# A change to a kernel

A Trainium2 kernel in raw Bass. Each change is traced through the code before it is run; then its result is given, and at the end why.

## The inputs

From the reference program:

~~~python
D_MODEL = 1024
BATCH = 1
SEQ = 512
DEPTH = 1
CHUNK = 64
EPS = 1e-6
FFN_DIM = 2816
GLA_HEADS = 4
GLA_DK = D_MODEL // 2
GLA_DV = D_MODEL
GLA_HK = GLA_DK // GLA_HEADS
GLA_HV = GLA_DV // GLA_HEADS
GLA_GK_RANK = 16
GLA_GATE_NORM = 16.0
SSM_D_INNER = 2 * D_MODEL
SSM_HEADDIM = 64
SSM_HEADS = SSM_D_INNER // SSM_HEADDIM
SSM_GROUPS = 8
SSM_HPG = SSM_HEADS // SSM_GROUPS
SSM_DSTATE = 128
SSM_CONV = 4
SSM_CONV_DIM = SSM_D_INNER + 2 * SSM_GROUPS * SSM_DSTATE
ATT_HEADS = 16
ATT_HD = D_MODEL // ATT_HEADS
ATT_W = ATT_HEADS * ATT_HD
ATT_LEFT_CHUNKS = 8
ATT_MAX_REL = 256
N_BRANCH = 3
IN_SIZES = (GLA_DK, GLA_DK, GLA_DV, GLA_DV, GLA_GK_RANK, SSM_D_INNER, SSM_CONV_DIM, SSM_HEADS, ATT_W, ATT_W, ATT_W, N_BRANCH * D_MODEL)
N_IN = sum(IN_SIZES)
kernel_name = 'hybrid_gla_ssd_chunkattn_macaron'
F32 = jnp.float32
~~~

The reference program's inputs, by name, type and shape:

~~~text
x: float32 [1, 512, 1024]
ffn1_norm: float32 [1, 1024]
ffn1_w_gate: float32 [1, 1024, 2816]
ffn1_w_up: float32 [1, 1024, 2816]
ffn1_w_down: float32 [1, 2816, 1024]
mix_norm: float32 [1, 1024]
w_in: float32 [1, 1024, 15408]
gla_w_gk: float32 [1, 16, 512]
gla_b_gk: float32 [1, 512]
gla_norm: float32 [1, 256]
ssm_conv_w: float32 [1, 4, 4096]
ssm_conv_b: float32 [1, 4096]
ssm_dt_bias: float32 [1, 32]
ssm_A_log: float32 [1, 32]
ssm_D: float32 [1, 32]
ssm_norm: float32 [1, 2048]
attn_rel_bias: float32 [1, 513, 16]
gate_bias: float32 [1, 3072]
w_branch_gla: float32 [1, 1024, 1024]
w_branch_ssm: float32 [1, 2048, 1024]
w_branch_attn: float32 [1, 1024, 1024]
w_out: float32 [1, 1024, 1024]
ffn2_norm: float32 [1, 1024]
ffn2_w_gate: float32 [1, 1024, 2816]
ffn2_w_up: float32 [1, 1024, 2816]
ffn2_w_down: float32 [1, 2816, 1024]
final_norm: float32 [1024]
~~~

## The kernel

This version passes the check below. Parts that the changes do not touch are left out, as marked.

~~~python
from contextlib import ExitStack
import numpy as np
import concourse.bass as bass
from concourse import mybir
F32 = mybir.dt.float32
F32R = mybir.dt.float32r
ALU = mybir.AluOpType
ACT = mybir.ActivationFunctionType
P = 128
T = 512
D = 1024
KT = D // P
FFN = 2816
FT = FFN // P
TT = T // P
CH = 64
NCH = T // CH
HG = 4
NG = 8
HPG = 4
# ... lines 21 to 33 left out
N_SMALL = N_DOWN1 + 3 * KT
N_SSM = N_SMALL + 1
# ... lines 36 to 75 left out
ROUND = {
    "scalar": {
        "conv_begun": 4, "conv_tanh": 4, "x_copied": 1, "b_copied": 1, "decay_exp": 1, "z_tanh": 2,
        "ssm_squares": 4, "ssm_scaled_act": 2, "ssm_hi": 2,
        "gla_exp": 1, "gla_kt_copied": 1, "gla_r_tanh": 2, "gla_squares": 4, "gla_hi": 2,
        "att_qk_hi": 4, "att_p": 4, "att_pt_a": 4, "att_hi": 2,
# ... lines 82 to 93 stand in the diff
        "gla_a_done": 1, "gla_kt_turned": 1, "gla_u_done": 2, "gla_o_done": 1, "gla_turned": 1,
        "att_s": 2, "att_s_mid": 2, "att_turned": 4, "att_pv": 2,
    },
}
PER = {name: k for sems in ROUND.values() for name, k in sems.items()}
def after(name, r, j=0):
    return PER[name] * (r + 1) + j + 1
def last(name, r):
    return PER[name] * (r + 1) + PER[name] if not isinstance(r, int) or r >= 0 else PER[name]
def build(nc, a, out):
    ctx = ExitStack()
    with ctx:
        def sb(name, shape, dt=F32, stack=None):
            return (stack or ctx).enter_context(nc.sbuf_tensor(name, shape, dt))
        h = sb("h", [P, KT, T])
        r = ExitStack()
        UH = sb("UH", [P, KT, T], F32R, r)
        UL = sb("UL", [P, KT, T], F32R, r)
        r.close()
        r = ExitStack()
        GH = sb("GH", [P, KT, T], F32R, r)
        GL = sb("GL", [P, KT, T], F32R, r)
# ... lines 116 to 126 stand in the diff
        WH01 = sb("WH01", [P, 2 * SLAB + TM_LATER], F32R)
        causal = sb("causal", [P, CH])
        half_gate_bias = sb("half_gate_bias", [P, 3 * KT])
# ... lines 130 to 136 left out
        ggrp = sb("ggrp", [P, 8])
# ... lines 138 to 155 left out
        gsc = sb("gsc", [P, 24, HPG])
# ... lines 157 to 167 left out
        early.close()
# ... lines 169 to 171 left out
        r = ExitStack()
# ... lines 173 to 175 left out
        HL = sb("HL", [P, FT, T], F32R, r)
        hid = sb("hid", [P, RING, T], F32, r)
        r.close()
        NH = sb("NH", [P, KT, T], F32R)
# ... lines 180 to 187 stand in the diff
        w.close()
        SL = sb("SL", [P, 2 * NG, T], F32R, r)
        w = ExitStack()
        XT = sb("XT", [P, 2, T], F32, w)
        BT = sb("BT", [P, T], F32, w)
        CT = sb("CT", [P, T], F32, w)
# ... lines 194 to 196 left out
        prep = ExitStack()
        dtv = sb("dtv", [P, T], F32, prep)
        dtw = sb("dtw", [P, 6, P], F32, prep)
        prep.close()
        XDT = sb("XDT", [P, TT, 256], F32, w)
        XTE = sb("XTE", [P, TT, 256], F32, w)
# ... lines 203 to 205 left out
        XD = sb("XD", [P, TT, 256], F32, w)
# ... lines 207 to 214 left out
        Y = sb("Y", [P, TT, 256], F32, w)
# ... lines 216 to 262 left out
        G = ctx.enter_context(nc.psum_tensor("G", [P, 3, T], F32))
        I01 = ctx.enter_context(nc.psum_tensor("I01", [P, 2 * T], F32))
        I2 = ctx.enter_context(nc.psum_tensor("I2", [P, T], F32))
        I34 = ctx.enter_context(nc.psum_tensor("I34", [P, 2 * T], F32))
        kept_rows = nc.dram_tensor("kept_rows", (2, TT * HS, CH), F32, kind="Internal").ap()
        sems = {}
        def sem(name):
            sems[name] = ctx.enter_context(nc.semaphore(name))
            return sems[name]
        slab_landed = [sem(f"slab_landed{s}") for s in range(RING)]
        split_hi, split_lo, slab_done = sem("split_hi"), sem("split_lo"), sem("slab_done")
        g_free = [sem(f"g_free{s}") for s in range(3)]
        gate_scaled, gate_ready, gate_rms, hid_ready, hh_ready, hl_ready = (
            sem("gate_scaled"), sem("gate_ready"), sem("gate_rms"), sem("hid_ready"), sem("hh_ready"), sem("hl_ready"))
        h_updated, squared, acc_updated = sem("h_updated"), sem("squared"), sem("acc_updated")
        acc_clear = sem("acc_clear")
        norm_sums, norm_var, norm_rstd, norm_bc = (
            sem("norm_sums"), sem("norm_var"), sem("norm_rstd"), sem("norm_bc"))
        ut_ready, uh_ready, ul_ready = sem("ut_ready"), sem("uh_ready"), sem("ul_ready")
        rms_ready, raw_taps, z_scaled, z_gated = (
            sem("rms_ready"), sem("raw_taps"), sem("z_scaled"), sem("z_gated"))
        x_landed = [sem(f"x_landed{m}") for m in range(KT)]
        first_landed, first_hi, first_lo, second_hi = (
            sem("first_landed"), sem("first_hi"), sem("first_lo"), sem("second_hi"))
# ... lines 287 to 293 stand in the diff
        dt_act, dt_dve, dt_pe = sem("dt_act"), sem("dt_dve"), sem("dt_pe")
        rows_turned, rows_copied, rows_kept, rows_landed, decay_bounded = (
            sem("rows_turned"), sem("rows_copied"), sem("rows_kept"), sem("rows_landed"), sem("decay_bounded"))
        gk_act, gk_dve, gk_pe, gk_pool = sem("gk_act"), sem("gk_dve"), sem("gk_pe"), sem("gk_pool")
        bias_landed = [sem(f"bias_landed{s}") for s in range(2)]
        bias_masked = sem("bias_masked")
        taps = sem("taps")
        for group in ROUND.values():
            for name in group:
                sem(name)
        def inc(ins, name):
            return ins.then_inc(sems[name], 1)
# ... lines 306 to 330 left out
        def _(sp):
# ... lines 332 to 336 left out
            sp.dma_start(cst[:, 0:C_CONV], a["cst"][:, 0:C_CONV]).then_inc(cst_landed, 16)
            cut = FIRST_PIECE * P
            sp.dma_start(RAW[:, 0, 0:cut], slabs[0, :, 0:cut]).then_inc(first_landed, 16)
            sp.dma_start(RAW[:, 0, cut:SLAB], slabs[0, :, cut:SLAB]).then_inc(slab_landed[0], 16)
            for m in range(X_BY_ACT, KT):
                sp.dma_start(h[:, m, :], a["x"][:, m, :]).then_inc(x_landed[m], 16)
            load(At(1))
            sp.wait_ge(x_landed[KT - 1], 16)
            load(At(2))
            sp.dma_start(cst[:, C_CONV:], a["cst"][:, C_CONV:]).then_inc(cst_rest, 16)
            sp.wait_ge(consts, N_CONSTS)
            for k in range(3):
                sp.dma_start(wgk_raw[32 * k:32 * k + 16, :], a["wgk"]).then_inc(wgk_landed, 16)
            def next_load(n):
                sp.wait_ge(split_lo, n.value - (RING - 1))
                load(n)
            def move_x(g):
# ... lines 354 to 361 stand in the diff
                    next_load(At(n))
                with sp.Fori(whole, end // RING) as i:
                    for j in range(RING):
                        next_load(At(j, i, RING))
                for n in range(end // RING * RING, end):
# ... lines 367 to 391 stand in the diff
                sp.dma_start(out[:, m:m + 2, HALVES[0]], h[:, m:m + 2, HALVES[0]]).then_inc(stored, 16)
            for m in range(1, KT, 2):
                sp.wait_ge(out_ready, KT + m + 1)
                sp.dma_start(out[:, m, HALVES[1]], h[:, m, HALVES[1]]).then_inc(stored, 16)
        @block.gpsimd
        def _(pool):
# ... lines 398 to 423 left out
                cols = slice(2 * half_no, 2 * half_no + 2)
                nc.gpsimd.tensor_tensor(rstd4[:, cols], var4[:, cols], minus_half[:, cols], ALU.pow).then_inc(norm_rstd, 1)
# ... lines 426 to 431 stand in the diff
                pool.wait_ge(sems["ssm_scaled_act"], last("ssm_scaled_act", g - 1))
                inc(nc.gpsimd.tensor_tensor(var4[:, 0:TT], ss4[:], four_eps[:], ALU.add), "ssm_var")
                pool.wait_ge(sems["ssm_var"], after("ssm_var", g))
                inc(nc.gpsimd.tensor_tensor(rstd4[:, 0:TT], var4[:, 0:TT], minus_half[:, 0:TT], ALU.pow), "ssm_rstd")
            def gla(hd):
                pool.wait_ge(sems["gla_var"], after("gla_var", hd))
                inc(nc.gpsimd.tensor_tensor(rstd4[:, 0:TT], var4[:, 0:TT], minus_half[:, 0:TT], ALU.pow), "gla_rstd")
            def ffn(f):
# ... lines 440 to 443 left out
                with pool.Fori(0, FT // 3) as i:
# ... lines 445 to 450 left out
            nc.gpsimd.tensor_tensor(WGK[32:64, :], wgk_raw[32:64, :], WGK[32:64, :].bitcast(F32),
                                    ALU.subtract).then_inc(wgk_split, 1)
# ... lines 453 to 462 stand in the diff
            for hd in range(HG - 1):
                gla(hd)
# ... lines 465 to 474 left out
        def _(pe):
# ... lines 476 to 542 left out
            def tm_tile(n, wn, j, thirds=range(3), source=(NH, NL)):
                if j == 0 and thirds[0] == 0:
                    need_hi(n)
                dst = G[:, (wn + j // 2).slot, (j % 2) * 256:(j % 2 + 1) * 256]
# ... lines 547 to 593 left out
            def last_half(half_no, steps):
                n0 = N_DOWN2 + 3 * (KT - 1)
                dst = (I01[:, T:T + 256], I34[:, 0:256])[half_no]
# ... lines 597 to 610 left out
            def ffn(f):
# ... lines 612 to 648 left out
                def down(m, t, c, n):
# ... lines 650 to 653 left out
                    blocks(I01[:, t * T:(t + 1) * T], n, *DOWN_K[c], HH, HL, c == 0, c == 2).then_inc(slab_done, 1)
# ... lines 655 to 687 left out
            def ssm_turn(g):
                pe.wait_ge(sems["conv_done"], last("conv_done", g))
                pe.wait_ge(sems["ssm_y"], last("ssm_y", g - 1))
# ... lines 691 to 699 left out
            def ssm_cb_u(g):
# ... lines 701 to 705 left out
                pe.wait_ge(sems["xte_ready"], after("xte_ready", g))
                pe.wait_ge(sems["xdt_ready"], after("xdt_ready", g))
                pe.wait_ge(sems["x_copied"], after("x_copied", g))
# ... lines 709 to 712 left out
                pe.wait_ge(sems["ssm_y"], after("ssm_y", g - 1, 0))
# ... lines 714 to 724 left out
            def ssm_inter(g):
                pe.wait_ge(sems["ssm_chain"], last("ssm_chain", g))
                for c in range(NCH):
                    if c == NCH - 2:
                        pe.wait_ge(sems["m_ready"], after("m_ready", g))
# ... lines 730 to 811 left out
            pe.wait_ge(sems["ssm_lo"], last("ssm_lo", 3))
# ... lines 813 to 819 left out
            need_slab(n + 4)
            pe.wait_ge(sems["ssm_lo"], last("ssm_lo", NG - 2))
            output_part(n + 4, wn + 1, KT, 2 * KT - 2, SH, SL, False, False)
# ... lines 823 to 829 stand in the diff
                dst = (I01[:, 0:T], I01[:, T:], I34[:, 0:T], I34[:, T:])[hd]
                ins = mm(dst, WGK[:, hd * P:(hd + 1) * P], LR[:], start=True, stop=True)
            ins.then_inc(gk_pe, 1)
            output_part(n + 4, wn + 1, 2 * KT - 2, 2 * KT, SH, SL, False, True, KT - 2)
            output_part(n + 5, wn + 3, 2 * KT - 2, 2 * KT, SH, SL, False, True, KT - 2)
            with pe.Fori(0, 2) as i:
# ... lines 836 to 989 left out
        def _(act):
# ... lines 991 to 997 left out
            A = nc.scalar.activation
# ... lines 999 to 1005 left out
            def raw_hi(m, stage):
# ... lines 1007 to 1011 left out
                A(UH[:, bass.ds(m, 1), :].rearrange("p a t -> p (a t)"), h[:, bass.ds(m, 1), :].rearrange("p a t -> p (a t)"),
                  ACT.Copy, scale=cst[:, bass.ds((C_N1, C_NM, C_N2)[k] + m, 1)]).then_inc(uh_ready, 1)
            def square(m, k, slot, wait=True):
# ... lines 1015 to 1019 left out
                A(sq[:, slot, :], h[:, bass.ds(m, 1), :].rearrange("p a t -> p (a t)"), ACT.Square).then_inc(squared, 1)
# ... lines 1021 to 1025 left out
            def ffn(f):
# ... lines 1027 to 1029 left out
                def tile(ft, n, t, weights=True):
# ... lines 1031 to 1033 left out
                    A(hid[:, t, :], hid[:, t, :], ACT.Silu).then_inc(gate_ready, 1)
# ... lines 1035 to 1050 left out
                def down(m, n, t):
# ... lines 1052 to 1061 left out
                    if f and isinstance(m, int) and m == KT - 1:
                        act.wait_ge(acc_updated, 8 * 3 + m + 1)
                        for half_no in range(2):
                            act.wait_ge(h_updated, RES0 + 16 + KT + half_no)
                            cols = HALVES[half_no]
                            A(sq[:, t, cols], h[:, m, cols], ACT.Square).then_inc(squared, 1)
# ... lines 1068 to 1074 left out
            def dt_exp():
                act.wait_ge(cst_rest, 16)
                act.wait_ge(dt_dve, DT_ABS)
                A(dtw[:, 2, :], dtw[:, 1, :], ACT.Exp, scale=-1.0).then_inc(dt_act, 1)
                A(minus_a[:], cst[:, C_ALOG:C_ALOG + HS], ACT.Exp).then_inc(dt_act, 1)
# ... lines 1080 to 1091 left out
            def decays_bound(g):
                act.wait_ge(sems["seg_ready"], after("seg_ready", g))
                A(M[:], M[:], ACT.Relu, scale=-1.0).then_inc(decay_bounded, 1)
# ... lines 1095 to 1097 left out
            def decay_exps():
                act.wait_ge(dt_pe, 2)
                flat = SC[:].rearrange("p r h -> p (r h)")
                nc.scalar.copy(flat[:, 24 * HS:28 * HS], I34[:, 0:128]).then_inc(dt_act, 1)
                A(flat[:, 12 * HS:16 * HS], I34[:, 0:128], ACT.Exp).then_inc(dt_act, 1)
                A(flat[:, 8 * HS:12 * HS], I34[:, 128:256], ACT.Exp).then_inc(dt_act, 1)
                for odd, src in enumerate((I34[:, 256:384], I34[:, T:T + 128])):
                    A(SC[:, 16 + odd:24:2, :], src.rearrange("p (c h) -> p c h", h=HS), ACT.Exp).then_inc(dt_act, 1)
            def conv_begin(p, t, n, wn, weights=True):
# ... lines 1107 to 1112 left out
                act.wait_ge(sems["conv_done"], after("conv_done", p, t - 2))
# ... lines 1114 to 1123 left out
            def raw_z(n, wn):
                act.wait_ge(slab_done, n.value + 2)
                act.wait_ge(norm_rstd, 2)
                for j in range(TT):
                    bank = (wn + j // 2).slot
                    ins = A(ZS[:, j, :], G[:, bank, (j % 2) * 256:(j % 2 + 1) * 256], ACT.Copy, scale=rstd4[:, j:j + 1])
# ... lines 1130 to 1133 left out
            def z_tanh(p, n, wn):
                act.wait_ge(slab_done, n.value + 2)
                act.wait_ge(sems["conv_done"], last("conv_done", p))
                for s in range(2):
                    inc(A(TH[:, s, :], G[:, (wn + s).slot, :], ACT.Tanh, scale=0.5), "z_tanh")
                hi(n + 3)
            def ssm_copy_exp(g, n=None):
# ... lines 1141 to 1155 stand in the diff
                act.wait_ge(sems["u_done"], last("u_done", g - 1))
                inc(nc.scalar.copy(BK[:].rearrange("p j c -> p (j c)"), I2[:]), "b_copied")
                if n is not None:
                    hi(n)
            def squares(src, dump, dst, name, g, scale=1.0):
                for j in range(TT):
                    act.wait_ge(sems[name], after(name, g, j - 1))
                    inc(A(dump[:], src(j), ACT.Square, scale=scale, accum_out=dst[:, j:j + 1]), name)
            def ssm_squares(g):
                act.wait_ge(sems["ssm_y"], last("ssm_y", g))
                act.wait_ge(sems["ssm_chain"], last("ssm_chain", g))
                squares(lambda j: Y[:, j, :], ssm_dump, ss4, "ssm_squares", g, 1.0 / 16)
            def ssm_scale(g):
                act.wait_ge(sems["ssm_rstd"], last("ssm_rstd", g))
# ... lines 1170 to 1176 left out
            ssm_norm_cols = [ggrp[:, f:f + 1] for f in range(2)]
            gla_norm_cols = [cst[:, C_GN + f:C_GN + f + 1] for f in range(2)]
            def gate_tanh(wn, slot, n, col):
                act.wait_ge(slab_done, n.value + 1)
                A(gate_th[:, slot, :], G[:, wn.slot, :], ACT.Tanh, bias=half_gate_bias[:, bass.ds(col, 1)],
                  scale=0.5).then_inc(g_free[wn.slot], 1)
# ... lines 1183 to 1212 left out
            def ssm_first():
# ... lines 1214 to 1230 left out
                raw_z(n + 4, wn + 4)
                conv_begin(1, 0, n + 6, wn + 6, False)
                ssm_copy_exp(0, n + 8)
# ... lines 1234 to 1246 stand in the diff
                for f in range(2):
                    inc(A(SH[:, 2 * NG - 2 + f, :], I34[:, f * T:(f + 1) * T], ACT.Copy, scale=ssm_norm_cols[f]), "ssm_hi")
            def ssm_round(p, n, wn, inner, not_last=True):
                first = isinstance(p, int) and p == 1
                for t in range(4):
                    if first and t == 0:
# ... lines 1253 to 1255 left out
                    if t == 0 and not first:
                        ssm_copy_exp(inner, n + 3)
                    if first and t == 1:
# ... lines 1259 to 1267 stand in the diff
                decays_bound(p)
                if not_last:
                    rows_load(p + 1)
# ... lines 1271 to 1274 left out
            ssm_round(1, At(N_SSM + 6), At(W_SSM + 6), 0)
            with act.Fori(0, NG - 3) as i:
                ssm_round(i + 2, At(N_SSM + 12, i, 6), At(W_SSM + 12, i, 6), i + 1)
            ssm_round(NG - 1, At(N_SSM + 6 * (NG - 1)), At(W_SSM + 6 * (NG - 1)), NG - 2, False)
            g = NG - 1
            n, wn = At(N_MERGE1), At(W_MERGE1)
            gate_tanh(wn, 0, n, KT)
            hi(n + 3)
# ... lines 1283 to 1290 stand in the diff
            for s in (6, 7, 8):
                hi(n + s)
            act.preload_act_table_set("natural_log_exp_and_others")
            for hd in range(HG):
                act.wait_ge(gk_dve, 2 * (hd + 1))
                A(EX[:, hd, :], EX[:, hd, :], ACT.Exp, scale=-1.0).then_inc(gk_act, 1)
                act.wait_ge(gk_act, 2 * hd + 1)
                A(EX[:, hd, :], EX[:, hd, :], ACT.Ln, bias=1.0).then_inc(gk_act, 1)
# ... lines 1299 to 1316 left out
            def gla_proj(p, n, wn, inner):
# ... lines 1318 to 1321 left out
                if inner is not None:
                    act.wait_ge(sems["gla_kt_turned"], after("gla_kt_turned", inner))
# ... lines 1324 to 1401 left out
            def merge2_part(nt, kind, n, wn, ahead=True):
# ... lines 1403 to 1406 left out
                if kind == 3:
                    act.wait_ge(m_final, nt + 1)
                    A(MH[:, bass.ds(nt, 1), :].rearrange("p a t -> p (a t)"),
                      merged[:, bass.ds(nt, 1), :].rearrange("p a t -> p (a t)"), ACT.Copy,
                      scale=0.5).then_inc(mh_ready, 1)
# ... lines 1412 to 1454 left out
        def _(dve):
# ... lines 1456 to 1462 left out
            def tile_of(ap, k):
                return ap[:, bass.ds(k, 1), :].rearrange("p a t -> p (a t)")
            def lo(n):
# ... lines 1466 to 1468 left out
                V.tensor_tensor(slab(WL, n), RAW[:, n.slot, :], slab(WH, n).bitcast(F32),
                                ALU.subtract).then_inc(split_lo, 1)
# ... lines 1471 to 1477 left out
            def raw_lo(m, stage):
                dve.wait_ge(uh_ready, 8 * stage + m + 1)
                col = (C_N1, C_NM, None, C_N2)[stage]
                V.scalar_tensor_tensor(tile_of(UL, m), tile_of(h, m), cst[:, bass.ds(col + m, 1)],
                                       tile_of(UH, m).bitcast(F32), ALU.mult, ALU.subtract).then_inc(ul_ready, 1)
# ... lines 1483 to 1485 left out
            def take_rms(k):
                dve.wait_ge(norm_bc, k + 1)
                V.tensor_copy(rms[:], I34[:, 0:T]).then_inc(rms_ready, 1)
# ... lines 1489 to 1512 left out
            def ffn(f):
                n0, nd = (N_FFN1, N_DOWN1) if f == 0 else (N_FFN2, N_DOWN2)
                def tile(ft, n, t):
                    first = isinstance(ft, int) and ft == 0
# ... lines 1517 to 1535 left out
                    V.tensor_tensor(tile_of(HL, ft), hid[:, t, :], tile_of(HH, ft).bitcast(F32),
                                    ALU.subtract).then_inc(hl_ready, 1)
# ... lines 1538 to 1615 left out
            def norm_mixer():
# ... lines 1617 to 1619 left out
                def scaled_lo(m):
                    dve.wait_ge(uh_ready, 16 + m + 1)
                    V.tensor_tensor(NL[:, m, :], un[:, m, :], NH[:, m, :].bitcast(F32),
                                    ALU.subtract).then_inc(ul_ready, 1)
# ... lines 1624 to 1653 left out
                V.tensor_tensor(LR[64:LR_ROWS, :], dtv[64:LR_ROWS, :], LR[64:LR_ROWS, :].bitcast(F32),
                                ALU.subtract).then_inc(lr_ready, 1)
# ... lines 1656 to 1661 left out
            def group_scalars(g):
                inc(V.tensor_copy(gsc[:], SC[:, 0:24, bass.ds(HPG * g, HPG)]), "group_const")
                dve.wait_ge(sems["group_const"], after("group_const", g))
            def decay_logs(g):
                dve.wait_ge(rows_landed, 32 * (g + 1))
                dve.wait_ge(sems["intra_done"], last("intra_done", g - 1))
                inc(V.tensor_tensor(M[:], cum_rows[:].rearrange("p (j r t) -> p j r t", j=TT, t=CH),
                                    bc(SC[:, 24:28, bass.ds(HPG * g, HPG)], CH), ALU.subtract), "seg_ready")
            def group_norm(g):
                dve.wait_ge(sems["x_copied"], last("x_copied", g - 1))
                inc(V.tensor_copy(ggrp[:, 2:6], cst[:, bass.ds(C_GRP + 6 * g + 2, 4)]), "group_norm")
            def group_gain(g):
# ... lines 1674 to 1696 stand in the diff
            def conv_taps(p, t, n, wn, taps_back=(1, 2, 3)):
                raw = isinstance(p, int) and p == 0
                cv, src = CV[:, t % 2, :], raw_x(t) if raw else G[:, wn.slot, :]
# ... lines 1700 to 1710 left out
            def conv_silu(p, t):
# ... lines 1712 to 1717 left out
                dst = (XT[:, 0, :], XT[:, 1, :], BT[:], CT[:])[t]
                inc(V.scalar_tensor_tensor(dst, TH[:, t % 2, :], 1.0, CV[:, t % 2, :], ALU.add, ALU.mult), "conv_done")
# ... lines 1720 to 1724 left out
                                           ALU.mult).then_inc(g_free[(wn + s).slot], 1)
            def rows(k):
                return bc(gsc[:, 4 * k:4 * k + 4, :].rearrange("p j r -> p (j r)"), CH)
# ... lines 1728 to 1752 stand in the diff
                inc(V.tensor_tensor(CBM[:], I2[:, 0:256].rearrange("p (j t) -> p j t", t=CH),
                                    causal[:].unsqueeze(1).to_broadcast([P, TT, CH]), ALU.mult), "cb_masked")
            def ssm_m(g):
                dve.wait_ge(sems["cb_masked"], after("cb_masked", g))
                dve.wait_ge(sems["decay_exp"], after("decay_exp", g))
                inc(V.tensor_tensor(M[:], M[:], CBM[:].unsqueeze(2).to_broadcast([P, TT, HPG, CH]), ALU.mult),
                    "m_ready")
            def ssm_chain(g):
# ... lines 1761 to 1763 left out
                for c in range(7):
# ... lines 1765 to 1767 left out
                        inc(V.tensor_copy(SS[:, 1, :], u), "ssm_chain")
                        k += 1
                    else:
                        dve.wait_ge(sems["ssm_chain"], after("ssm_chain", g, k - 1))
# ... lines 1772 to 1774 left out
                        dve.wait_ge(sems["ssm_chain"], after("ssm_chain", g, k - 1))
                        inc(V.tensor_tensor(SS[:, c + 1, :], ST[:], u, ALU.add), "ssm_chain")
                        k += 1
                assert k == PER["ssm_chain"]
            def ssm_y(g):
                dve.wait_ge(sems["inter_done"], after("inter_done", g))
                if not isinstance(g, int) or g > 0:
                    dve.wait_ge(y_blocks, g)
                yf = Y[:].rearrange("p j c -> p (j c)")
                inc(V.tensor_tensor(heads(yf), heads(I34[:]), rows(3), ALU.mult), "ssm_y")
                dve.wait_ge(sems["ssm_y"], after("ssm_y", g, 0))
                dve.wait_ge(sems["intra_done"], after("intra_done", g))
                inc(V.tensor_tensor(yf, yf, I01[:], ALU.add), "ssm_y")
                dve.wait_ge(sems["ssm_y"], after("ssm_y", g, 1))
                dve.wait_ge(sems["x_copied"], after("x_copied", g))
                inc(V.tensor_tensor(yf, yf, XD[:].rearrange("p j c -> p (j c)"), ALU.add), "ssm_y")
                dve.wait_ge(sems["ssm_y"], after("ssm_y", g, 2))
                inc(V.tensor_tensor(yf, yf, ZS[:].rearrange("p j c -> p (j c)"), ALU.mult), "ssm_y")
            def ssm_scale(g):
                dve.wait_ge(sems["ssm_rstd"], last("ssm_rstd", g))
                for j in range(TT // 2, TT):
                    inc(V.tensor_scalar(Y[:, j, :], Y[:, j, :], rstd4[:, j:j + 1], None, ALU.mult), "ssm_scaled")
            def evict_lo(src, dH, dL, k0, scale, hi_name, g, name):
                for f in range(2):
                    dve.wait_ge(sems[hi_name], after(hi_name, g, f))
                    inc(V.scalar_tensor_tensor(tile_of(dL, k0 + f), src[:, f * T:(f + 1) * T], scale[f],
                                               tile_of(dH, k0 + f).bitcast(F32), ALU.mult, ALU.subtract), name)
            def take_output(wn, gate_wn, n, slot, nt):
                dve.wait_ge(g_free[gate_wn.slot], gate_wn.read)
                dve.wait_ge(slab_done, n.value + 1)
                dst = gate_th[:, slot, :] if nt is None else tile_of(merged, nt)
                V.scalar_tensor_tensor(dst, gate_th[:, slot, :], 1.0, G[:, wn.slot, :],
                                       ALU.add, ALU.mult).then_inc(g_free[wn.slot], 1)
            def merge2_part(nt, kind, n, wn, gate_wn):
# ... lines 1809 to 1815 left out
                if kind == 3:
                    dve.wait_ge(mh_ready, nt + 1)
                    V.scalar_tensor_tensor(tile_of(ML, nt), tile_of(merged, nt), 0.5, tile_of(MH, nt).bitcast(F32),
                                           ALU.mult, ALU.subtract).then_inc(ml_ready, 1)
# ... lines 1820 to 1830 left out
            V.tensor_tensor(slab(WL, At(0))[:, 0:cut], RAW[:, 0, 0:cut], slab(WH, At(0))[:, 0:cut].bitcast(F32),
                            ALU.subtract).then_inc(first_lo, 1)
            raw_lo(1, 0)
            dve.wait_ge(split_hi, 1)
            V.tensor_tensor(slab(WL, At(0))[:, cut:SLAB], RAW[:, 0, cut:SLAB], slab(WH, At(0))[:, cut:SLAB].bitcast(F32),
                            ALU.subtract).then_inc(split_lo, 1)
# ... lines 1837 to 1864 left out
            def first_z():
                for s in range(2):
                    z = ZS[:, 2 * s:2 * s + 2, :]
                    dve.wait_ge(sems["z_tanh"], after("z_tanh", 0, s))
                    V.scalar_tensor_tensor(z, Y[:, 2 * s:2 * s + 2, :], 1.0, z, ALU.add, ALU.mult).then_inc(z_gated, 1)
                dve.wait_ge(z_gated, 2)
            def ssm_round(p, n, wn, inner):
                first = isinstance(p, int)
# ... lines 1873 to 1875 left out
                for t in range(4):
                    if t == 2 and first:
                        lo(n + 5)
                    if t == 1 and first:
                        ssm_cb(inner)
                        ssm_chain(inner)
                    if t or not first:
                        conv_taps(p, t, n + t, wn + t)
                    if t == 1 and first:
                        ssm_m(inner)
                    if t == 0 and not first:
# ... lines 1887 to 1894 stand in the diff
                        ssm_m(inner)
                    if t == 2 and first:
# ... lines 1897 to 1902 stand in the diff
                        ssm_y(inner)
                if first:
                    ssm_scale(inner)
                decay_logs(p)
                if not first:
                    ssm_scale(inner)
                turn_y(inner)
                z_silu(p, wn + 4)
                lo(n + 7)
# ... lines 1912 to 1918 stand in the diff
            ssm_first()
            ssm_round(1, At(N_SSM + 6), At(W_SSM + 6), 0)
            with dve.Fori(0, NG - 2) as i:
                taps_n[0] = 0
                taps_base[0] = 8 * i + 16
                ssm_round(i + 2, At(N_SSM + 12, i, 6), At(W_SSM + 12, i, 6), i + 1)
            g = NG - 1
# ... lines 1926 to 1930 left out
            ssm_chain(g)
            ssm_m(g)
# ... lines 1933 to 1939 stand in the diff
            lo(n + 6)
            take_output(wn + 1, wn, n + 4, 0, 0)
# ... lines 1942 to 1945 left out
            for hd in range(HG):
                src = (I01[:, 0:T], I01[:, T:], I34[:, 0:T], I34[:, T:])[hd]
# ... lines 1948 to 1961 left out
            for hd in range(HG):
                dve.wait_ge(gk_act, 2 * hd + 2)
                V.scalar_tensor_tensor(TB[:, hd % 2, :], BB[:, hd, :], 0.0, EX[:, hd, :], ALU.min,
                                       ALU.subtract).then_inc(gk_dve, 1)
# ... lines 1966 to 2017 left out
            def gla_out(hd):
                dve.wait_ge(sems["gla_squares"], last("gla_squares", hd))
                inc(V.tensor_scalar(var4[:, 0:TT], gss4[:], 4.0 / 256, 4 * EPS, ALU.mult, ALU.add), "gla_var")
                dve.wait_ge(sems["gla_rstd"], last("gla_rstd", hd))
# ... lines 2022 to 2027 left out
            def att_score(q, f, e):
# ... lines 2029 to 2033 left out
                for i in (3, 2, 0, 1):
                    o, wd = P_OFF[i], (i + 1) * P
                    inc(V.tensor_tensor_reduce(out=PR[:, e, o:o + wd], in0=head_psum(e, o, wd), in1=bias[:, e, T - wd:T],
                                               scale=1.0, scalar=-3.0e38, op0=ALU.add, op1=ALU.max,
# ... lines 2038 to 2059 left out
            def att_qk_lo(q, t):
# ... lines 2061 to 2064 left out
                V.scalar_tensor_tensor((AQL, AKL)[kind][:, f, :], G[:, wn.slot, :], (ATT_SCALE, 1.0)[kind],
                                       (AQH, AKH)[kind][:, f, :].bitcast(F32), ALU.mult,
                                       ALU.subtract).then_inc(g_free[wn.slot], 1)
# ... lines 2068 to 2126 left out
def score_order():
    starts = []
    for e, tiles in enumerate(((3, 2, 1, 0), (1, 3, 2, 0))):
        at = 0
# ... lines 2131 to 2134 left out
    return tuple((e, i, which) for at, e, i, which in sorted(starts, key=lambda s: s[:2]))
# ... lines 2136 to 2151 left out
    return np.concatenate(parts, axis=1).reshape(-1, P, SLAB)
# ... lines 2153 to 2158 left out
    for at in (0, 32, 64):
# ... lines 2160 to 2223 left out
~~~

## The check

Each version is built for the chip and then run in the instruction-level simulator with its race detector on. The run must end, and the outputs must be finite and agree with the reference within bounds. A version can fail by a data race, a semaphore race, a deadlock, NaN or inf, wrong values, a read of memory that it has not written, or a refusal by the build. The simulator fills memory that was never written with NaN and refuses most reads of bytes that still belong to an earlier tile.

## Change 1, to the kernel above

~~~diff
--- before.py
+++ after.py
@@ -82,12 +82,12 @@
     },
     "vector": {
         "conv_const": 1, "group_const": 1, "group_norm": 1, "group_gain": 1, "seg_ready": 1, "xdt_ready": 1, "xte_ready": 1, "cb_masked": 1,
-        "m_ready": 1, "conv_done": 4, "ssm_chain": 13, "ssm_y": 4, "ssm_scaled": 2, "ssm_lo": 2,
+        "m_ready": 1, "conv_done": 4, "ssm_chain": 13, "ssm_y": 4, "ssm_scaled": 2,
         "gla_t": 2, "gla_qh": 1, "gla_qt": 1, "gla_kh": 1, "gla_a_masked": 1, "gla_chain": 7, "gla_var": 1,
         "gla_o_ready": 4, "gla_lo": 2,
         "att_scored": 16, "att_neg": 4, "att_recip": 4, "att_scaled": 16, "att_pt_b": 6, "att_lo": 2,
     },
-    "gpsimd": {"ssm_var": 1, "ssm_rstd": 1, "gla_rstd": 1},
+    "gpsimd": {"ssm_lo": 2, "ssm_var": 1, "ssm_rstd": 1, "gla_rstd": 1},
     "tensor": {
         "xb_turned": 1, "cb_done": 1, "u_done": 2, "intra_done": 1, "inter_done": 1,
         "ssm_turned": 1,
@@ -116,11 +116,8 @@
         r.close()
         r = ExitStack()
         sb("y_turned_at", [P, 2 * NG - 4, T], F32, r)
-        y_turned = sb("y_turned", [P, 2 * TT, P], F32, r)
-        r.close()
-        r = ExitStack()
-        sb("x_turned_at", [P, 2 * NG - 2, T], F32, r)
-        x_turned = sb("x_turned", [P, 8, P], F32, r)
+        y_turned = sb("y_turned", [P, 4, 2 * TT, 32], F32, r)
+        x_turned = sb("x_turned", [P, 4, 2 * TT, 32], F32, r)
         r.close()
         SH = sb("SH", [P, 2 * NG, T], F32R)
         RAW = sb("RAW", [P, RING, SLAB])
@@ -180,8 +177,9 @@
         NL = sb("NL", [P, KT, T], F32R)
         r = ExitStack()
         w = ExitStack()
-        sb("x_tokens_at", [P, 2 * NG - 2, T], F32, w)
-        x_tokens = sb("x_tokens", [P, TT, 256], F32, w)
+        sb("y_rows_at", [P, 2 * NG - 4, T], F32, w)
+        y_rows = sb("y_rows", [P, 4, 2 * TT, 32], F32, w)
+        x_tokens = sb("x_tokens", [P, 4, 2 * TT, 32], F32, w)
         w.close()
         w = ExitStack()
         SU = sb("SU", [P, 2 * NG, T], F32, w)
@@ -287,7 +285,8 @@
         cst_landed, cst_rest, wgk_landed, wgk_split, lr_split = (
             sem("cst_landed"), sem("cst_rest"), sem("wgk_landed"), sem("wgk_split"), sem("lr_split"))
         x_blocks, x_moved = sem("x_blocks"), sem("x_moved")
-        y_blocks, y_moved = sem("y_blocks"), sem("y_moved")
+        y_blocks, y_moved, y_scaled, ssm_lo_end = (
+            sem("y_blocks"), sem("y_moved"), sem("y_scaled"), sem("ssm_lo_end"))
         consts, half_bias, lr_ready = sem("consts"), sem("half_bias"), sem("lr_ready")
         m_sum, m_final, mh_ready, ml_ready = sem("m_sum"), sem("m_final"), sem("mh_ready"), sem("ml_ready")
         out_ready, stored, last_done = sem("out_ready"), sem("stored"), sem("last_done")
@@ -354,8 +353,7 @@
                 sp.wait_ge(x_blocks, g)
                 for b in range(4):
                     for q in range(4):
-                        sp.dma_start(x_tokens[32 * q:32 * q + 32, :, :].rearrange("p j (f c) -> p (j f) c", f=2)[:, :, 32 * b:32 * b + 32],
-                                     x_turned[32 * b:32 * b + 32, :, 32 * q:32 * q + 32]).then_inc(x_moved, 16)
+                        sp.dma_start(x_tokens[32 * q:32 * q + 32, b], x_turned[32 * b:32 * b + 32, q]).then_inc(x_moved, 16)
             def loads(begin, end):
                 whole = -(-begin // RING)
                 for n in range(begin, whole * RING):
@@ -367,25 +365,24 @@
                     next_load(At(n))
             def move_y(g, parts):
                 sp.wait_ge(y_blocks, g + 1)
+                if parts[0] == 0 and (not isinstance(g, int) or g > 0):
+                    sp.wait_ge(y_scaled, 2 * g)
                 for b in parts:
                     for q in range(4):
-                        sp.dma_start(SU[32 * q:32 * q + 32, bass.ds(2 * g, 2), :].rearrange("p f (j c) -> p (f j) c", c=P)[:, :, 32 * b:32 * b + 32],
-                                     y_turned[32 * b:32 * b + 32, :, 32 * q:32 * q + 32]).then_inc(y_moved, 16)
-            ahead = N_SSM + 15
+                        sp.dma_start(y_rows[32 * q:32 * q + 32, b], y_turned[32 * b:32 * b + 32, q]).then_inc(y_moved, 16)
+            ahead = N_SSM + 14
             loads(RING, ahead)
             move_x(1)
             next_load(At(ahead))
-            move_y(0, (0, 1))
             next_load(At(ahead + 1))
-            move_y(0, (2, 3))
+            move_y(0, (0, 1, 2, 3))
             with sp.Fori(0, NG - 2) as i:
                 for j in range(2, 6):
                     next_load(At(ahead + j, i, 6))
                 move_x(i + 2)
                 next_load(At(ahead + 6, i, 6))
-                move_y(i + 1, (0, 1))
                 next_load(At(ahead + 7, i, 6))
-                move_y(i + 1, (2, 3))
+                move_y(i + 1, (0, 1, 2, 3))
             loads(ahead + 6 * (NG - 2) + 2, N_SLABS)
             for m in range(0, KT, 2):
                 sp.wait_ge(out_ready, m + 2)
@@ -426,6 +423,11 @@
             def norm(k):
                 pool.wait_ge(norm_var, k + 1)
                 nc.gpsimd.tensor_tensor(rstd4[:, 0:TT], var4[:, 0:TT], minus_half[:, 0:TT], ALU.pow).then_inc(norm_rstd, 1)
+            def ssm_lo(g, at=0):
+                pool.wait_ge(sems["ssm_hi"], last("ssm_hi", g))
+                pair = bass.ds(2 * g, 2)
+                ins = nc.gpsimd.tensor_tensor(SL[:, pair, :], SU[:, bass.ds(2 * (g + at), 2), :], SH[:, pair, :].bitcast(F32), ALU.subtract)
+                ins.then_inc(sems["ssm_lo"], 2)
             def ssm(g):
                 pool.wait_ge(sems["ssm_squares"], last("ssm_squares", g))
                 pool.wait_ge(sems["ssm_scaled"], last("ssm_scaled", g - 1))
@@ -453,10 +455,13 @@
             pool.wait_ge(wgk_split, 2)
             ffn(0)
             norm(1)
-            with pool.Fori(0, NG - 1) as i:
+            ssm(0)
+            with pool.Fori(1, NG - 1) as i:
+                ssm_lo(i - 1)
                 ssm(i)
+            ssm_lo(NG - 2, 1)
             ssm(NG - 1)
-            pool.wait_ge(sems["ssm_lo"], last("ssm_lo", NG - 1))
+            pool.wait_ge(ssm_lo_end, 2)
             nc.gpsimd.memset(RM[:], 1.0).then_inc(gk_pool, 1)
             pool.wait_ge(gk_pool, 1)
             nc.gpsimd.memset(RM[:].rearrange("p (c t) -> p c t", t=CH)[:, :, 0:1], 0.0).then_inc(gk_pool, 1)
@@ -823,7 +828,7 @@
             ssm_turn_back(g)
             need_slab(n + 5)
             output_part(n + 5, wn + 3, KT, 2 * KT - 2, SH, SL, False, False)
-            pe.wait_ge(sems["ssm_lo"], last("ssm_lo", NG - 1))
+            pe.wait_ge(ssm_lo_end, 2)
             pe.wait_ge(lr_ready, 1)
             pe.wait_ge(wgk_split, 2)
             for hd in range(HG):
@@ -1141,15 +1146,19 @@
                 initial = isinstance(g, int) and g == 0
                 if initial:
                     act.wait_ge(sems["xb_turned"], after("xb_turned", g))
-                    source = I01[:].rearrange("p (j c) -> p j c", j=TT)
                 else:
                     act.wait_ge(x_moved, 256 * g)
-                    source = x_tokens
                 act.wait_ge(sems["ssm_y"], last("ssm_y", g - 1))
                 act.wait_ge(sems["group_norm"], after("group_norm", g))
                 for rr in range(HPG):
-                    ins = A(XD[:, :, rr * CH:(rr + 1) * CH], source[:, :, rr * CH:(rr + 1) * CH], ACT.Copy,
-                            scale=ggrp[:, 2 + rr:3 + rr])
+                    if initial:
+                        dst = XD[:, :, rr * CH:(rr + 1) * CH]
+                        source = I01[:].rearrange("p (j c) -> p j c", j=TT)[:, :, rr * CH:(rr + 1) * CH]
+                    else:
+                        dst = XD[:, :, rr * CH:(rr + 1) * CH].rearrange("p j (b c) -> p j b c", c=32)
+                        source = x_tokens.rearrange("p b (j f) c -> p f j b c", f=2)[
+                            :, rr // 2, :, 2 * (rr % 2):2 * (rr % 2) + 2, :]
+                    ins = A(dst, source, ACT.Copy, scale=ggrp[:, 2 + rr:3 + rr])
                 inc(ins, "x_copied")
                 if not initial:
                     act.wait_ge(sems["xb_turned"], after("xb_turned", g))
@@ -1234,13 +1243,16 @@
                 for s in range(2):
                     act.wait_ge(z_scaled, 2 * s + 2)
                     inc(A(Y[:, 2 * s:2 * s + 2, :], ZS[:, 2 * s:2 * s + 2, :], ACT.Tanh, scale=0.5), "z_tanh")
-            def ssm_hi(g):
+            def ssm_hi(g, at=0):
                 act.wait_ge(sems["group_gain"], after("group_gain", g))
                 act.wait_ge(y_moved, 256 * (g + 1))
                 for f in range(2):
-                    inc(A(SH[:, bass.ds(2 * g + f, 1), :].rearrange("p a t -> p (a t)"),
-                          SU[:, bass.ds(2 * g + f, 1), :].rearrange("p a t -> p (a t)"),
-                          ACT.Copy, scale=ssm_norm_cols[f]), "ssm_hi")
+                    A(SU[:, bass.ds(2 * (g + at) + f, 1), :].rearrange("p a (j b c) -> p (a j) b c", b=4, c=32),
+                      y_rows[:, :, TT * f:TT * f + TT, :].rearrange("p b j c -> p j b c"),
+                      ACT.Copy, scale=ssm_norm_cols[f]).then_inc(y_scaled, 1)
+                act.wait_ge(y_scaled, 2 * g + 2)
+                for f in range(2):
+                    inc(A(SH[:, bass.ds(2 * g + f, 1), :], SU[:, bass.ds(2 * (g + at) + f, 1), :], ACT.Copy), "ssm_hi")
             def ssm_hi_last():
                 act.wait_ge(sems["group_gain"], after("group_gain", NG - 1))
                 act.wait_ge(sems["ssm_turned"], last("ssm_turned", 0))
@@ -1259,9 +1271,9 @@
                         decays_bound(0)
                         rows_load(1)
                         decays(0)
+                    if t == 2 and not first:
+                        ssm_hi(inner - 1)
                     if t == 3:
-                        if not first:
-                            ssm_hi(inner - 1)
                         ssm_squares(inner)
                     conv_tanh(p, t, wn + t)
                 ssm_scale(inner)
@@ -1283,8 +1295,8 @@
             ssm_copy_exp(g)
             hi(n + 4)
             gate_tanh(wn + 2, 1, n + 2, KT + 1)
+            ssm_hi(g - 1, 1)
             hi(n + 5)
-            ssm_hi(g - 1)
             ssm_squares(g)
             ssm_scale(g)
             ssm_hi_last()
@@ -1674,23 +1686,22 @@
                 dve.wait_ge(sems["ssm_hi"], last("ssm_hi", g - 1))
                 dve.wait_ge(sems["ssm_lo"], last("ssm_lo", g - 1))
                 inc(V.tensor_copy(ggrp[:, 0:2], cst[:, bass.ds(C_GRP + 6 * g, 2)]), "group_gain")
-            def ssm_lo(g):
-                dve.wait_ge(sems["group_gain"], after("group_gain", g))
-                dve.wait_ge(y_moved, 256 * (g + 1))
-                for f in range(2):
-                    dve.wait_ge(sems["ssm_hi"], after("ssm_hi", g, f))
-                    inc(V.scalar_tensor_tensor(tile_of(SL, 2 * g + f), tile_of(SU, 2 * g + f), ssm_norm_cols[f],
-                                               tile_of(SH, 2 * g + f).bitcast(F32), ALU.mult, ALU.subtract), "ssm_lo")
             def ssm_lo_last():
                 dve.wait_ge(sems["group_gain"], after("group_gain", NG - 1))
-                evict_lo(I34, SH, SL, 2 * NG - 2, ssm_norm_cols, "ssm_hi", NG - 1, "ssm_lo")
+                dve.wait_ge(sems["ssm_lo"], last("ssm_lo", NG - 2))
+                for f in range(2):
+                    dve.wait_ge(sems["ssm_hi"], after("ssm_hi", NG - 1, f))
+                    V.scalar_tensor_tensor(SL[:, 2 * NG - 2 + f, :], I34[:, f * T:(f + 1) * T], ssm_norm_cols[f],
+                                           SH[:, 2 * NG - 2 + f, :].bitcast(F32), ALU.mult,
+                                           ALU.subtract).then_inc(ssm_lo_end, 1)
             def turn_y(g):
                 dve.wait_ge(sems["ssm_scaled"], last("ssm_scaled", g))
                 dve.wait_ge(sems["ssm_scaled_act"], last("ssm_scaled_act", g))
                 if not isinstance(g, int) or g > 0:
                     dve.wait_ge(y_moved, 256 * g)
                 for f in range(2):
-                    ins = V.transpose(y_turned[:, TT * f:TT * f + TT, :], Y[:, :, f * P:(f + 1) * P])
+                    ins = V.transpose(y_turned[:, :, TT * f:TT * f + TT, :].rearrange("p q j c -> p j q c"),
+                                      Y[:, :, f * P:(f + 1) * P].rearrange("p j (q c) -> p j q c", c=32))
                 ins.then_inc(y_blocks, 1)
             taps_n = [0]
             taps_base = [0]
@@ -1728,25 +1739,33 @@
             def heads(ap):
                 return ap.rearrange("p (q c) -> p q c", c=CH)
             def ssm_x(g):
-                if isinstance(g, int) and g == 0:
-                    source = heads(I01[:])
+                initial = isinstance(g, int) and g == 0
+                if initial:
                     dve.wait_ge(sems["x_copied"], after("x_copied", g))
                 else:
-                    source = x_tokens.rearrange("p j (r c) -> p (j r) c", c=CH)
                     dve.wait_ge(x_moved, 256 * g)
                 dve.wait_ge(sems["u_done"], last("u_done", g - 1))
-                inc(V.tensor_tensor(XTE[:].rearrange("p j (r c) -> p (j r) c", c=CH), source, rows(2),
-                                    ALU.mult), "xte_ready")
-                dve.wait_ge(sems["intra_done"], last("intra_done", g - 1))
-                inc(V.tensor_tensor(XDT[:].rearrange("p j (r c) -> p (j r) c", c=CH), source, rows(1),
-                                    ALU.mult), "xdt_ready")
+                for dst, k, name in ((XTE, 2, "xte_ready"), (XDT, 1, "xdt_ready")):
+                    if k == 1:
+                        dve.wait_ge(sems["intra_done"], last("intra_done", g - 1))
+                    if initial:
+                        ins = V.tensor_tensor(dst[:].rearrange("p j (r c) -> p (j r) c", c=CH), heads(I01[:]), rows(k),
+                                              ALU.mult)
+                    else:
+                        for s in range(2):
+                            by_tile = gsc[:, 4 * k:4 * k + 4, :].rearrange("p j (f s) -> p s (j f)", s=2)[:, s, :]
+                            ins = V.tensor_tensor(
+                                dst[:].rearrange("p j (f s b c) -> p s b (j f) c", f=2, s=2, c=32)[:, s],
+                                x_tokens[:, 2 * s:2 * s + 2],
+                                by_tile.unsqueeze(1).unsqueeze(3).to_broadcast([P, 2, 2 * TT, 32]), ALU.mult)
+                    inc(ins, name)
             def turn_x(g):
                 dve.wait_ge(sems["conv_done"], after("conv_done", g, 1))
                 dve.wait_ge(x_moved, 256 * (g - 1))
                 dve.wait_ge(sems["x_copied"], after("x_copied", g - 1))
                 for f in range(2):
-                    ins = V.transpose(x_turned.rearrange("p (j f) c -> p f j c", f=2)[:, f, :, :],
-                                      XT[:, f, :].rearrange("p (j c) -> p j c", c=P))
+                    ins = V.transpose(x_turned.rearrange("p q (j f) c -> p f j q c", f=2)[:, f],
+                                      XT[:, f, :].rearrange("p (j q c) -> p j q c", q=4, c=32))
                 ins.then_inc(x_blocks, 1)
             def ssm_cb(g):
                 dve.wait_ge(sems["cb_done"], after("cb_done", g))
@@ -1887,8 +1906,6 @@
                         ssm_x(inner)
                     if t != 2 or not first:
                         lo(n + t + 3)
-                    if t == 2:
-                        turn_x(p)
                     if t == 1 and not first:
                         ssm_cb(inner)
                         ssm_chain(inner)
@@ -1897,6 +1914,8 @@
                         first_z()
                         ssm_y(inner)
                     conv_silu(p, t)
+                    if t == 1:
+                        turn_x(p)
                     if t == 0 and first:
                         decay_logs(0)
                     if t == 2 and not first:
@@ -1912,7 +1931,6 @@
                 group_scalars(p)
                 lo(n + 8)
                 if not first:
-                    ssm_lo(inner - 1)
                     group_gain(inner)
             ssm_norm_cols = [ggrp[:, f:f + 1] for f in range(2)]
             gla_norm_cols = [cst[:, C_GN + f:C_GN + f + 1] for f in range(2)]
@@ -1933,7 +1951,6 @@
             lo(n + 4)
             ssm_y(g)
             lo(n + 5)
-            ssm_lo(g - 1)
             group_gain(g)
             ssm_scale(g)
             ssm_lo_last()
~~~

### Trace

1. The diff in order.
   - ROUND: `ssm_lo` moves from vector to gpsimd, still 2 per round.
   - Layout: `y_turned` and `x_turned` become [P,4,8,32] and share one stack; `y_rows` and `x_tokens` likewise, after a spacer of 2*NG-4 = 12 tiles.
   - Semaphores: `y_scaled` and `ssm_lo_end` are new.
   - SP: `move_x` and `move_y` copy contiguous blocks; `ahead` goes from N_SSM+15 to +14; `move_y` waits on `y_scaled`.
   - Pool: `ssm_lo(g, at)` is new; the loop splits.
   - PE: waits `ssm_lo_end` 2.
   - ACT: `ssm_copy_exp` reads the new layout; `ssm_hi` has a scaling stage; its place moves.
   - DVE: `ssm_lo` goes, and `ssm_lo_last`, `turn_y`, `ssm_x` and `turn_x` change; `turn_x` moves to t == 1.

2. Sizes. One [P,4,8,32] fp32 tile is 1024 elements, 4096 bytes, equal to two T-slots of 2048 bytes. Before, y_turned sat in slots 12..13 of its region and x_turned in 14..15. After, y_turned is 12..13 and x_turned 14..15. The other region had SU over slots 0..15 and x_tokens at 14..15. Now y_rows is at 12..13 and x_tokens at 14..15. No byte growth.

3. Does y_rows collide with SU? SU pair g occupies slots 2g, 2g+1. Pairs 0..5 fill slots 0..11. Pair 6 would fill 12..13, which is y_rows. The last calls are `ssm_hi(g - 1, 1)` with g = 7 and `ssm_lo(NG - 2, 1)`: both index 2*(6+1) = 14, slots 14..15, which is x_tokens. Group 7's x_tokens readers are `ssm_copy_exp(7)` on ACT and `ssm_x(7)` on DVE. ACT issues `ssm_hi(6,1)` after `ssm_copy_exp(7)`. DVE's ssm_x(7) precedes what ACT has waited on? The wait in ssm_hi is `group_gain` after(6), which DVE raises at the end of round 7, before the g = 7 tail that contains ssm_x(7). The `y_moved >= 256*7` wait also hangs on turn_y(6), in round 7.

4. Is ACT's write to slots 14..15 then ordered after DVE's ssm_x(7) read? Between them on ACT come `ssm_copy_exp(g)`, `hi(n+4)` and `gate_tanh(wn+2, 1, n+2, KT+1)`. The latter waits `slab_done >= n+3`, a PE signal. Slab order on PE in the tail: `ssm_cb_u(g)` waits `xte_ready` and `xdt_ready` after g. If PE runs ssm_cb_u(7) before slab n+2 is finished, the chain closes. The printed PE lines show `need_slab(n + 4)` after `pe.wait_ge(sems["ssm_lo"], last("ssm_lo", NG - 2))` nearby, but the place of ssm_cb_u(7) among slabs n..n+2 is left out. `hi(n+4)` also depends on RING buffers. The old tail issued ssm_hi later, after `hi(n + 5)`. The new placement looks chosen for just this ordering, directly after the gate on n+2.

5. Other printed orders for the same place. XT, BT and dispatch aside, ssm_copy_exp(7) waits for `xb_turned` after 7 and `u_done` last(6), neither of which includes ssm_x(7). So the ordering rests on slab_done and PE program order, in omitted lines. DVE's own order: ssm_x(7) sits early in the tail, before `ssm_chain(g)`. The deciding lines are not printed.

6. y_rows versus earlier SU users. SU slots 0..11 are written by ACT from pair 0 on. That region previously received DMA for the same g under the same names, at the same time or earlier; ACT now writes after y_moved, so the previous occupants have gone by then. y_rows at slots 12..13: the old version first wrote slots 0..1 at move_y(0); slots 12..13 were first written at move_y(6). Which tensors lie there (NL ends before, XT and others are after w.close in SL's stack)? SL is in stack r and comes after w.close(), so SU and SL overlay the NL-following area: the w stacks of x_tokens and SU are closed before it, and SL is [P,16,T], at the same address as SU only if w also starts there. The printed lines are `w.close()`, `SL = sb(..., r)`; the w closed there holds SU and perhaps more.

7. If SL occupied SU's bytes then `ssm_lo` would write SL pair g over SU pair g in place. Old DVE ssm_lo read tile SU(2g+f) and wrote SL(2g+f): in place, consistent with aliasing. SL pair g in slots 2g, 2g+1. That explains `at`: SU pair 6 must avoid y_rows slots 12..13. With at=1 Pool reads slots 14..15 and writes SL pair 6, slots 12..13, over y_rows. y_rows' last reader is ACT's scaling for g = 6, followed by `act.wait_ge(y_scaled, 2*g+2)` and the ssm_hi increments; Pool waits `ssm_hi` last(6). Closed. Then `ssm_lo_last` writes SL 14..15 over SU slots 14..15 read by Pool; DVE waits `ssm_lo` last(NG-2) first. Closed, which is what that added wait serves.

8. y_rows reuse: move_y(g) waits `y_scaled >= 2g`; ACT for g-1 raises it to 2g. g=1: 2, g=6: 12. The count for group 0..6 ends at 14, `2*g+2` for g = 6. The first SP waits are exact.

9. y_turned: turn_y(g) waits y_moved 256*g before overwriting; 16 DMAs of 16 make 256 per group. x_moved the same; move_x(g) waits x_blocks g, turn_x(1) waits x_moved 0. Does move_x(g) overwrite x_tokens while group g-1 readers are active? turn_x(p) waits x_copied(p-1), and DVE's own ssm_x(p-1) comes, for non-first rounds, at t == 0, before turn_x at t == 1. The DMA waits x_blocks. DVE program order alone is not completion, yet on DVE the instruction attached to x_blocks comes later in a strict FIFO, and conv_done(g,1), waited for by turn_x, follows xte/xdt on the same queue. First round: inner 0 reads I01, so x_tokens is free. Both sides close.

10. Does turn_x at t==1 read both XT halves? It waits `conv_done` after(g,1), and conv_silu(p,1) is just above it. Good. x_turned's slots 14..15 alias whatever y_turned's stack overlays, unchanged bytes.

11. Transpose geometry. The Trainium skill's Vector page gives 32×32 blocks. Output x_turned[32b+c', q, jf, i] holds XT[32b+i, f, j*128+32q+c'] . The DMA puts block (b,q) at partitions 32q, column b: x_tokens[32q+c', b, jf, i] = XT feature 32b+i, token j*128+32q+c'. Channel f*128+32b+i. In `ssm_copy_exp`, rr = 2f+s covers b = 2s, 2s+1: `rr // 2` is f, `2*(rr % 2)` is b. Right. ssm_x: x index order (f s b c), dst [:, s] gives (b, (j f), c); x_tokens[:, 2s:2s+2] is (b, jf, c); gsc row order j, head = f*2+s, matched. XDT and XTE write disjoint s halves with the increment on the last; both on DVE.

12. y: y_turned row index TT*f+j. `ssm_hi` reads y_rows[:, :, TT*f:TT*f+TT, :] as p j b c, writes a (j b c): feature order? Here y_rows[32q+c', b, (f j), i]: partition is channel 32q+c' of Y, token 128j+32b+i. Destination column 128j+32b+i. Right. SH = fp32r of SU scaled, SL = SU − SH: same mathematics.

13. Deadlock: SP next_load versus ordering. Moving move_x one slab earlier pairs with turn_x one step earlier (t == 2 to t == 1). move_y(i+1) needs y_scaled 2(i+1), from ssm_hi(i) at t == 2 in ACT's round p = i+2 (inner-1 = i). SP does move_y(i+1) whose data turn_y(i+1) sits at the end of round i+2. So ssm_hi(i) at t == 2 precedes turn_y(i+1). Before it, loads needed by t == 2 are earlier in SP's list. group_gain(i) comes at the end of round i+1. For ssm_hi(0) in round 2: group_gain(0) must come in round 1 or before; that path `if not first` skips round 1, and DVE's `ssm_first` lines are unchanged and omitted. Old ssm_hi needed the same.

14. DVE group_gain(inner) waits ssm_lo last(inner-1) = 2*inner+2, from Pool. Pool loop: trip i does ssm_lo(i-1), then ssm(i). group_gain(1) in round 2 waits ssm_lo(0), which needs ssm_hi(0) at ACT t == 2 of round 2. Pool ssm(1) needs squares of ACT t == 3, after. ACT order hi then squares matches Pool. Tail: Pool ssm_lo(6,1), then ssm(7); ACT ssm_hi(6,1), ssm_squares(7). Matches. The increment of 2 on `ssm_lo` from one instruction gives last values directly; a wait at after(g, 1) would not break either. Semaphore offset: PER*(r+1)+... starts at PER for r = -1, so a primed start is needed; the priming engine is in omitted lines, driven by ROUND groups. `ssm_lo` in gpsimd could be primed by Pool; `last(-1)` = PER. The loop over `ROUND.values()` printed creates names across all groups, so the new place is covered.

15. Pool legality: SBUF operands only, two inputs and one output, fp32; allowed. Pool's SL write is per core's own partitions, and in place at equal offsets for g < 6. RM memset waits `ssm_lo_end` 2. PE waits ssm_lo last(3) = 10, last(6) = 16, then `ssm_lo_end`. Consistent.

16. Forecast: no printed line fails. The riskiest access is ACT's write of SU slots 14..15 over x_tokens against DVE's ssm_x(7), closed, if at all, by ACT's `slab_done` waits through PE order in unprinted lines. A pass is the likelier outcome, with a data race next.

Verdict before the run: it passes the check (chance of passing: 71 in 100).

### Result

The version passed the check. It also gave the right result on a Trainium2 chip.

## Why change 1 passed

A near version failed with a data race:

~~~text
RaceCondition: Single-core race (core 0)
WRITE(x_turned) without proper synchronization with prior op WRITE(SH) which is Activation instruction #243, but this WRITE is only synchronized with Activation instructions through #238.
Prior Instruction I-7143 : ACT Activation out=[dt.float32r@SH_set:R[Activation_tmp_7141][[8192, 128], [1, 512]]] in=[dt.float32@SU_set:R[Activation_tmp_7126][[8192, 128], [1, 512]], 0, 1, 0] func=ActivationFunctionType.Copy  update:S[ssm_hi]++1
Current Instruction I-9281 : DVE StreamTranspose wait:S[x_copied]>=R[DVE_tmp_9144] out=[dt.float32@x_turned_set:[[1024, 128], [64, 4], [256, 4], [1, 32]]] in=[dt.float32@XT_set:[[1024, 128], [1, 512]]] 
~~~

From that version to this one (the hunks that bear on the fault; 5 others are left out):

~~~diff
--- before.py
+++ after.py
@@ -116,8 +116,7 @@
         r.close()
         r = ExitStack()
+        sb("y_turned_at", [P, 2 * NG - 4, T], F32, r)
+        y_turned = sb("y_turned", [P, 4, 2 * TT, 32], F32, r)
         x_turned = sb("x_turned", [P, 4, 2 * TT, 32], F32, r)
-        x_tokens = sb("x_tokens", [P, 4, 2 * TT, 32], F32, r)
-        y_turned = sb("y_turned", [P, 4, 2 * TT, 32], F32, r)
-        y_rows = sb("y_rows", [P, 4, 2 * TT, 32], F32, r)
         r.close()
         SH = sb("SH", [P, 2 * NG, T], F32R)
@@ -178,4 +177,9 @@
         NL = sb("NL", [P, KT, T], F32R)
         r = ExitStack()
+        w = ExitStack()
+        sb("y_rows_at", [P, 2 * NG - 4, T], F32, w)
+        y_rows = sb("y_rows", [P, 4, 2 * TT, 32], F32, w)
+        x_tokens = sb("x_tokens", [P, 4, 2 * TT, 32], F32, w)
+        w.close()
         w = ExitStack()
         SU = sb("SU", [P, 2 * NG, T], F32, w)
~~~

The layout is the easiest place to break. `r.close()` stands directly before `SH = sb("SH", [P, 2 * NG, T], F32R)`, so `SH` takes the bytes of that stack. The spacer `sb("y_turned_at", [P, 2 * NG - 4, T], F32, r)` is 12 slots, which puts `y_turned` in `SH` slots 12..13 and `x_turned` in 14..15.

Pair g of `SH` is slots 2g and 2g+1. Only `ssm_hi(6, 1)` writes 12..13, after `act.wait_ge(y_moved, 256 * (g + 1))`, 1792, when every read of `y_turned` has landed. Only `ssm_hi_last` writes 14..15, and ACT has by then passed `act.wait_ge(x_moved, 256 * g)` with g = 7, also 1792.

The near version had no spacer: `x_turned`, `x_tokens`, `y_turned` and `y_rows` filled slots 0..7. The message names the ACT write of `SH` (#243) and the DVE transpose into `x_turned`, ordered only through #238. The group is not named. Likely it is `ssm_hi(0)` in round 2, on slots 0..1, against `turn_x(2)`, which waits for `x_copied` of group 1, raised before that `ssm_hi`. Later transposes would also overwrite kept `SH` data (not run).

The deciding rule, that a closed stack's bytes are reused, comes from the code; the message confirms the overlap.

The trace in hindsight. The forecast was right, but the main hazard was not examined. Step 2 counted the slots correctly, yet no step says that `SH` lies over `y_turned` and `x_turned`. Step 10 only has them alias "whatever y_turned's stack overlays".

Two details are false, and neither decides. Step 4 puts `need_slab(n + 4)` after the PE wait for `last("ssm_lo", NG - 2)`; the printed lines have it before. Step 6 puts `XT` in the stack of `SL`, but `SL` is in `r` and `XT` in a new `w`. Step 7 closes a real second risk: `at=1` keeps `SU` pair 6 out of `y_rows`, and, as `SL` takes `SU`'s bytes, `ssm_lo_last` waits for Pool.

Steps 4, 5 and 16 left the order of `ssm_hi(6, 1)` after `ssm_x(7)` to PE lines not printed. Step 6 guessed that earlier occupants were gone, and step 14 rested on unprinted priming. The check's pass settles these doubts for the simulator, without naming the closing line; the chip run shows only a right result.

To carry over. When scratch tiles move inside a stack that is closed before a larger tensor is allocated, map them to that tensor's slots and check that each slot's first write waits for the scratch tile's last use.
